# Last expert's down-projection weight split moved into idle gate/up buffers, plus a guard around the spare-block loop

A Trainium2 kernel in raw Bass, reviewed for correctness before it was run.

## The reference

~~~python
import math
import jax, jax.numpy as jnp
from jax import lax
import numpy as np
D_MODEL = 1024
BATCH = 1
SEQ = 1024
DEPTH = 1
D_MIX = D_MODEL
ATTN_WIDTH = D_MIX // 2
CONV_WIDTH = D_MIX - ATTN_WIDTH
DV = 128
N_ATTN_HEADS = ATTN_WIDTH // DV
DK = DV // 2
ROT_DIM = DK // 4
ROPE_THETA = 500000.0
Q_COLS = N_ATTN_HEADS * 2 * DK
K_COLS = N_ATTN_HEADS * 2 * DK
V_COLS = N_ATTN_HEADS * DV
IN_COLS = Q_COLS + K_COLS + V_COLS + 3 * CONV_WIDTH
CONV_K = 3
Q_BLOCK = 128
NORM_EPS = 1e-6
N_GROUPS = 4
EXPERTS_PER_GROUP = 8
N_EXPERTS = N_GROUPS * EXPERTS_PER_GROUP
TOP_K = 2
D_FF_EXPERT = D_MODEL // 2
MOE_BLOCK = 256
kernel_name = "hymba_diffattn_shortconv_hiermoe"
def rms_norm(x, gain, eps=NORM_EPS):
    xf = x.astype(jnp.float32)
    y = xf * lax.rsqrt(jnp.mean(xf * xf, axis=-1, keepdims=True) + eps)
    return (y * gain.astype(jnp.float32)).astype(x.dtype)
def partial_rotary(t, positions):
    half = ROT_DIM // 2
    freqs = ROPE_THETA ** (-jnp.arange(0, ROT_DIM, 2, dtype=jnp.float32) / ROT_DIM)
    ang = positions.astype(jnp.float32)[..., None] * freqs
    cos = jnp.cos(ang)[:, :, None, None, :]
    sin = jnp.sin(ang)[:, :, None, None, :]
    tf = t.astype(jnp.float32)
    t1, t2, rest = tf[..., :half], tf[..., half:ROT_DIM], tf[..., ROT_DIM:]
    out = jnp.concatenate([t1 * cos - t2 * sin, t2 * cos + t1 * sin, rest], axis=-1)
    return out.astype(t.dtype)
def diff_attention(q, k, v, lam, lambda_init, subln_gain):
    bsz, seq = q.shape[0], q.shape[1]
    scale = DK ** -0.5
    outs = []
    for i in range(seq // Q_BLOCK):
        q0 = i * Q_BLOCK
        end = q0 + Q_BLOCK
        qb = q[:, q0:end]
        kb = k[:, :end]
        vb = v[:, :end]
        s = jnp.einsum('bqhmd,bkhmd->bhmqk', qb, kb).astype(jnp.float32) * scale
        mask = jnp.arange(end)[None, :] <= (q0 + jnp.arange(Q_BLOCK))[:, None]
        s = jnp.where(mask, s, -jnp.inf)
        p = jax.nn.softmax(s, axis=-1)
        a = p[:, :, 0] - lam * p[:, :, 1]
        outs.append(jnp.einsum('bhqk,bkhd->bqhd', a.astype(v.dtype), vb))
    o = jnp.concatenate(outs, axis=1)
    o = rms_norm(o, subln_gain) * (1.0 - lambda_init)
    return o.reshape(bsz, seq, N_ATTN_HEADS * DV)
def short_conv(cb, cc, cu, conv_w, out_gain):
    y = cc * cu
    yp = jnp.pad(y, ((0, 0), (CONV_K - 1, 0), (0, 0)))
    seq = y.shape[1]
    z = sum(conv_w[j] * yp[:, j:j + seq] for j in range(CONV_K))
    return rms_norm(cb * z, out_gain)
def hier_moe(h, w_group_router, w_expert_router, w_gate, w_up, w_down):
    bsz, seq, d = h.shape
    xf = h.reshape(-1, d)
    n_tok = xf.shape[0]
    g_logits = (xf @ w_group_router).astype(jnp.float32)
    g_prob = jax.nn.softmax(g_logits, axis=-1)
    g_sel = jnp.argmax(g_logits, axis=-1)
    g_gate = jnp.take_along_axis(g_prob, g_sel[:, None], axis=-1)
    e_logits = jnp.einsum('nd,gde->nge', xf, w_expert_router).astype(jnp.float32)
    e_sel = jnp.take_along_axis(e_logits, g_sel[:, None, None], axis=1)[:, 0]
    top_v, top_i = lax.top_k(e_sel, TOP_K)
    weights = jax.nn.softmax(top_v, axis=-1) * g_gate
    expert_id = g_sel[:, None] * EXPERTS_PER_GROUP + top_i
    n_assign = n_tok * TOP_K
    flat_e = expert_id.reshape(-1)
    flat_w = weights.reshape(-1)
    flat_t = jnp.repeat(jnp.arange(n_tok, dtype=jnp.int32), TOP_K)
    order = jnp.argsort(flat_e)
    se, st, sw = flat_e[order], flat_t[order], flat_w[order]
    counts = jnp.bincount(flat_e, length=N_EXPERTS)
    starts = jnp.cumsum(counts) - counts
    padded = ((counts + MOE_BLOCK - 1) // MOE_BLOCK) * MOE_BLOCK
    pad_ends = jnp.cumsum(padded)
    pad_starts = pad_ends - padded
    dest = pad_starts[se] + (jnp.arange(n_assign) - starts[se])
    n_blocks = -(-n_assign // MOE_BLOCK) + N_EXPERTS
    rows = jnp.zeros((n_blocks * MOE_BLOCK, d), xf.dtype).at[dest].set(xf[st])
    block_start = jnp.arange(n_blocks) * MOE_BLOCK
    block_e = jnp.minimum(jnp.sum(pad_ends[None, :] <= block_start[:, None], axis=1), N_EXPERTS - 1)
    def expert_block(args):
        xb, e = args
        return (jax.nn.silu(xb @ w_gate[e]) * (xb @ w_up[e])) @ w_down[e]
    out_rows = lax.map(expert_block, (rows.reshape(n_blocks, MOE_BLOCK, d), block_e))
    out_rows = out_rows.reshape(n_blocks * MOE_BLOCK, d)
    y_assign = out_rows[dest] * sw[:, None].astype(out_rows.dtype)
    y = jax.ops.segment_sum(y_assign, st, num_segments=n_tok)
    return y.reshape(bsz, seq, d)
def setup_inputs(seed: int = 0) -> dict:
    key = jax.random.key(seed)
    ks = jax.random.split(key, 24)
    f32 = jnp.float32
    def nrm(k, shape, scale):
        return jax.random.normal(k, shape, f32) * scale
    def gain(k, shape):
        return 1.0 + 0.02 * jax.random.normal(k, shape, f32)
    x = jax.random.normal(ks[0], (BATCH, SEQ, D_MODEL), f32)
    offsets = jax.random.randint(ks[1], (BATCH, 1), 0, 1024, dtype=jnp.int32)
    positions = (offsets + jnp.arange(SEQ, dtype=jnp.int32)[None, :]).astype(jnp.int32)
    return {
        "x": x,
        "positions": positions,
        "attn_norm_gain": gain(ks[2], (DEPTH, D_MODEL)),
        "w_in": nrm(ks[3], (DEPTH, D_MODEL, IN_COLS), D_MODEL ** -0.5),
        "q_norm_gain": gain(ks[4], (DEPTH, DK)),
        "k_norm_gain": gain(ks[5], (DEPTH, DK)),
        "lambda_q1": nrm(ks[6], (DEPTH, DK), 0.1),
        "lambda_k1": nrm(ks[7], (DEPTH, DK), 0.1),
        "lambda_q2": nrm(ks[8], (DEPTH, DK), 0.1),
        "lambda_k2": nrm(ks[9], (DEPTH, DK), 0.1),
        "subln_gain": gain(ks[10], (DEPTH, DV)),
        "conv_w": nrm(ks[11], (DEPTH, CONV_K, CONV_WIDTH), CONV_K ** -0.5),
        "conv_out_gain": gain(ks[12], (DEPTH, CONV_WIDTH)),
        "w_out": nrm(ks[13], (DEPTH, D_MIX, D_MODEL), D_MIX ** -0.5),
        "ffn_norm_gain": gain(ks[14], (DEPTH, D_MODEL)),
        "w_group_router": nrm(ks[15], (DEPTH, D_MODEL, N_GROUPS), D_MODEL ** -0.5),
        "w_expert_router": nrm(ks[16], (DEPTH, N_GROUPS, D_MODEL, EXPERTS_PER_GROUP), D_MODEL ** -0.5),
        "w_gate": nrm(ks[17], (DEPTH, N_EXPERTS, D_MODEL, D_FF_EXPERT), D_MODEL ** -0.5),
        "w_up": nrm(ks[18], (DEPTH, N_EXPERTS, D_MODEL, D_FF_EXPERT), D_MODEL ** -0.5),
        "w_down": nrm(ks[19], (DEPTH, N_EXPERTS, D_FF_EXPERT, D_MODEL), D_FF_EXPERT ** -0.5),
    }
def reference(x, positions, attn_norm_gain, w_in, q_norm_gain, k_norm_gain,
              lambda_q1, lambda_k1, lambda_q2, lambda_k2, subln_gain, conv_w,
              conv_out_gain, w_out, ffn_norm_gain, w_group_router, w_expert_router,
              w_gate, w_up, w_down):
    bsz, seq, _ = x.shape
    splits = [Q_COLS, Q_COLS + K_COLS, Q_COLS + K_COLS + V_COLS,
              Q_COLS + K_COLS + V_COLS + CONV_WIDTH,
              Q_COLS + K_COLS + V_COLS + 2 * CONV_WIDTH]
    for l in range(DEPTH):
        lambda_init = 0.8 - 0.6 * math.exp(-0.3 * l)
        hn = rms_norm(x, attn_norm_gain[l])
        proj = hn @ w_in[l]
        q, k, v, cb, cc, cu = jnp.split(proj, splits, axis=-1)
        q = q.reshape(bsz, seq, N_ATTN_HEADS, 2, DK)
        k = k.reshape(bsz, seq, N_ATTN_HEADS, 2, DK)
        v = v.reshape(bsz, seq, N_ATTN_HEADS, DV)
        q = partial_rotary(rms_norm(q, q_norm_gain[l]), positions)
        k = partial_rotary(rms_norm(k, k_norm_gain[l]), positions)
        lam = (jnp.exp(jnp.sum(lambda_q1[l].astype(jnp.float32) * lambda_k1[l].astype(jnp.float32)))
               - jnp.exp(jnp.sum(lambda_q2[l].astype(jnp.float32) * lambda_k2[l].astype(jnp.float32)))
               + lambda_init)
        attn_o = diff_attention(q, k, v, lam, lambda_init, subln_gain[l])
        conv_o = short_conv(cb, cc, cu, conv_w[l], conv_out_gain[l])
        x = x + jnp.concatenate([attn_o, conv_o], axis=-1) @ w_out[l]
        hn2 = rms_norm(x, ffn_norm_gain[l])
        x = x + hier_moe(hn2, w_group_router[l], w_expert_router[l],
                         w_gate[l], w_up[l], w_down[l])
    return x
_drawn_inputs = setup_inputs
def setup_inputs(seed=0):
    import zlib
    import numpy as np
    out = dict(_drawn_inputs(seed))
    spreads = {}
    factors = {'q_norm_gain': 3.172,
     'k_norm_gain': 3.496,
     'lambda_q1': 2.882,
     'lambda_k2': 6.07,
     'subln_gain': 11.991,
     'conv_out_gain': 10.747,
     'ffn_norm_gain': 6.108}
    for name, (base, spread) in spreads.items():
        noise = np.random.default_rng([zlib.crc32(name.encode()), seed]).standard_normal(out[name].shape)
        drawn = base * np.exp(spread * noise) if base else spread * noise
        out[name] = __import__('jax').numpy.asarray(drawn.astype(out[name].dtype))
    for name, factor in factors.items():
        out[name] = (out[name] * factor).astype(out[name].dtype)
    return out
~~~

## The kernel before

This version passed the check below.

Parts that the change does not touch are left out, as marked.

~~~python
from contextlib import ExitStack
import concourse.bass as bass
from concourse import mybir
F32 = mybir.dt.float32
F32R = mybir.dt.float32r
BF16 = mybir.dt.bfloat16
U32 = mybir.dt.uint32
I32 = mybir.dt.int32
ALU = mybir.AluOpType
ACT = mybir.ActivationFunctionType
AX = mybir.AxisListType
P = 128
T = 1024
D = 1024
NT = T // P
KC = D // P
HEADS = 4
DV = 128
DK = 64
PIECES = 4
CONV = 512
CT = CONV // P
ROT = 16
THETA = 500000.0
EPS = 1e-6
GROUPS = 4
PER_GROUP = 8
E = GROUPS * PER_GROUP
FF = 512
FC = FF // P
TOP_K = 2
COL_Q, COL_K, COL_V, COL_B, COL_C, COL_U = 0, 512, 1024, 1536, 2048, 2560
LAMBDA_INIT = 0.2
MASKED = -1e30
SLOTS = 96
MORE = (T - 1) // SLOTS
SPARE = (T * TOP_K - E) // SLOTS
BLOCKS = E + SPARE
NO_TOKEN = T
KB = 1024
class Shared:
    pass
class Order:
    def __init__(self, eng, sem):
        self.eng, self.sem, self.n, self.start, self.i, self.steps = eng, sem, 0, 0, None, 0
    def value(self, n):
# ... lines 47 to 51 left out
    def wait(self, n):
        self.eng.wait_ge(self.sem, self.value(n))
    def then(self, ins):
        self.wait(self.mark(ins))
# ... lines 56 to 60 left out
def layer_kernel(nc, x, positions, attn_norm_gain, w_in, q_norm_gain, k_norm_gain, lambda_q1,
# ... lines 62 to 65 left out
    with ctx:
        base = nc.sbuf_base
        slab = 207 * KB
        ctx.enter_context(nc.sbuf_tensor("slab", [P, slab], mybir.dt.uint8))
# ... lines 70 to 72 left out
        ps = ctx.enter_context(nc.psum_tensor("banks", [P, 8, 512], F32))
        def sem(name):
            return ctx.enter_context(nc.semaphore(name))
        xn2_rows = nc.dram_tensor("xn2_rows", [T, D], F32, kind="Internal").ap()
# ... lines 77 to 217 left out
        with nc.Block() as block:
# ... lines 219 to 268 left out
            def _(act):
# ... lines 270 to 277 left out
                for t in range(NT):
# ... lines 279 to 284 left out
                    if t in (4, 5):
                        act.wait_ge(z_raw_in[t - 4], 16)
                        act.copy(z_hi[t - 4][:], z_raw[t - 4][:]).then_inc(z_hi_ready[t - 4], 1)
            @block.vector
            def _(dve):
# ... lines 290 to 344 left out
        def round_q(act, n):
            act.copy(piece(q_hi, n), piece(q_raw, n).rearrange("p c j n -> p c (j n)")).then_inc(q_hi_ready, 1)
        def low_q(pool, n, count):
            pool.wait_ge(q_hi_ready, count)
            pool.tensor_tensor(piece(q_lo, n), piece(q_raw, n).rearrange("p c j n -> p c (j n)"),
                               piece(q_hi, n).bitcast(F32), ALU.subtract).then_inc(q_lo_ready, 1)
        with nc.Block() as block:
# ... lines 352 to 360 left out
            def _(act):
                def copy_c(m):
                    act.wait_ge(z_multiplied[0], m + 2)
                    act.wait_ge(cu_ready, m + 1)
                    act.copy(c_sb[:], ps[:, 0:2, :]).then_inc(c_copied, 1)
                with act.Fori(0, CT - 1) as m:
                    copy_c(m)
                    for s in range(2):
                        act.wait_ge(z_raw_in[s], m * 16 + 32)
                        act.wait_ge(z_multiplied[s], m + 2)
                        act.copy(z_hi[s][:], z_raw[s][:]).then_inc(z_hi_ready[s], 1)
                copy_c(CT - 1)
                act.wait_ge(q_in, 48)
# ... lines 374 to 390 left out
            def _(dve):
# ... lines 392 to 399 left out
                ROUND = 12582912.0
                TWO_PI = (6.28125, 1.93500518798828125e-3, 3.0199159819567e-7)
# ... lines 402 to 463 left out
        lo_ready = [sem(f"lo_ready{k}") for k in range(6)]
        def load_gate_up(eng, e, b, q, done=None):
            slot = raw[b][q][:].rearrange("p (g c n) -> p g c n", g=2, c=2)
            for g, w in enumerate((w_gate, w_up)):
                rows_of = w[0, bass.ds(e, 1)].rearrange("a (p c) n -> p (a c) n", c=KC)
                eng.dma_start(slot[:, g, :, :], rows_of[:, 2 * q:2 * q + 2, :]).then_inc(done or loaded[b][q], 16)
        def load_down(eng, e, b, q, done=None):
            rows_of = w_down[0, bass.ds(e, 1)].rearrange("a (p c) n -> p (a c) n", c=FC)
            eng.dma_start(raw[b][4 + q][:].rearrange("p (c n) -> p c n", c=2),
# ... lines 473 to 507 left out
        experts(nc, sem, s)
def low_half(nc, dve, t, hi_ready, hi, lo, ps, ready):
    b = t % 2
    dve.wait_ge(hi_ready, t + 1)
    cols = slice(t * P, (t + 1) * P)
    dve.tensor_tensor(lo[:, :, cols].rearrange("p (a c) q -> p a c q", a=2),
                      ps[:, 2 * b:2 * b + 2, :].rearrange("p a (c q) -> p a c q", q=P),
                      hi[:, :, cols].bitcast(F32).rearrange("p (a c) q -> p a c q", a=2),
                      ALU.subtract).then_inc(ready, 1)
def product_T(pe, ps, bank, w_hi, w_lo, xT_hi, xT_lo):
    for half in range(2):
        cols = slice(half * 512, (half + 1) * 512)
# ... lines 520 to 532 left out
def heads(nc, sem, s):
# ... lines 534 to 562 left out
    def bank_cols(b, n):
        return ps[:, b:b + 2, :].rearrange("p a n -> p (a n)")[:, 0:n]
    def another(eng, h):
        return eng.If(h < HEADS - 1)
    def score_cols(m, n):
        return bank_cols(2 + 2 * m, n)
    with nc.Block() as block:
# ... lines 570 to 581 left out
        def _(act):
            own = Order(act, act_steps)
            with act.Fori(0, HEADS) as h:
                own.enter(h, NT)
                for i in range(NT + 1):
                    if i < NT:
# ... lines 588 to 590 left out
                        act.activation(s.qk_sq[:], ps[:, 2 + i % 4, 0:256].rearrange("p (g d) -> p g d", g=4),
                                       ACT.Square, scale=DK ** -0.5).then_inc(qk_squared, 1)
                        act.copy(s.v_sb[:, i, :], ps[:, 2 + i % 4, 256:384]).then_inc(v_copied, 1)
                    if i == 1:
                        act.wait_ge(s.b_in, h * 16 + 16)
                        act.wait_ge(bz_used, h * 2 + 2)
                        act.copy(s.b_hi[:], s.b_raw[:]).then_inc(s.b_hi_ready, 1)
                    if i >= 1:
                        b, cols = (i - 1) % 2, slice((i - 1) * P, i * P)
                        act.wait_ge(turned, h * NT + i)
                        act.copy(s.q_stack[:, :, cols], ps[:, 6 + b, 0:256].rearrange("p (m q) -> p m q", m=2)).then_inc(stack_hi, 1)
                        act.copy(s.k_hi[:, :, cols], ps[:, 6 + b, 256:512].rearrange("p (m q) -> p m q", m=2)).then_inc(stack_hi, 1)
                for step in range(NT + 4):
                    t = step - 2
                    if 0 <= t < NT:
                        act.wait_ge(maps_turned, h * NT + (t + 1))
                        if t >= 2:
                            act.wait_ge(pv_done, h * NT + (t - 1))
                        act.copy(s.mapsT[t % 2][:, 0:t + 1, :], bank_cols(6, (t + 1) * P).rearrange("p (k q) -> p k q", q=P)).then_inc(mapsT_copied, 1)
                    if step < NT:
                        n = (step + 1) * P
# ... lines 612 to 747 left out
        def _(pe):
            for primed in (b_multiplied, exp_done[0], exp_done[1], oT_copied):
                pe.sem_inc(primed, 1)
            with pe.Fori(0, HEADS) as h:
# ... lines 752 to 772 left out
                for step in range(NT + 4):
# ... lines 774 to 814 left out
                    if NT <= step < NT + 2:
                        with another(pe, h):
# ... lines 817 to 819 left out
                            s.project(pe, h + 1, step - NT)
            pe.nop()
def mix_out(nc, sem, s):
    ps = s.ps
# ... lines 824 to 846 left out
    pool_steps = sem("pool_steps_mix")
    def turns(eng, turn):
        with eng.Fori(0, (NT - 2) // 2) as j:
            for b in range(2):
                turn(j * 2 + b, j + b, b, True)
        turn(NT - 2, (NT - 1) // 2, 0, True)
        turn(NT - 1, None, 1, False)
    with nc.Block() as block:
        @block.sync
        def _(sp):
# ... lines 857 to 860 left out
            def turn(t, half, b, more):
# ... lines 862 to 864 left out
                sp.dma_start(s.xn2_rows[bass.ds(t * P, P), :], s.hn[b][:].rearrange("p c q -> p (c q)")).then_inc(hn_stored, 16)
                if not isinstance(t, int):
                    sp.dma_start(s.x_again[b][:], s.x_rows[bass.ds(t * P + 2 * P, P), :]).then_inc(xa_in[b], 16)
                sp.wait_ge(h_stored, t * 16 + 16)
                sp.wait_ge(hn_stored, t * 16 + 16)
                sp.sem_inc(stored, 1)
            with sp.Fori(0, (NT - 2) // 2) as j:
                for b in range(2):
                    turn(j * 2 + b, j + b, b, True)
# ... lines 874 to 881 left out
        def _(pool):
# ... lines 883 to 889 left out
            pool.tensor_tensor(s.rstd_c[:], s.rstd_c[:], s.neg_half[:], ALU.pow).then_inc(conv_rstd, 1)
            with pool.Fori(0, NT // 2) as j:
                own.enter(j, 2)
                for b in range(2):
# ... lines 894 to 898 left out
        def _(act):
            def round_mix(t, b):
                act.copy(s.m_hi[b][:], s.mixT[:, :, bass.ds(t * P, P)]).then_inc(m_hi_ready, 1)
            round_mix(0, 0)
            act.wait_ge(s.wo_in, 32)
            for k in range(KC):
                act.copy(s.wo_hi[:, k, :], s.wo_raw[:, k, :]).then_inc(wo_hi_ready, 1)
            round_mix(1, 1)
            def turn(t, half, b, more):
                if not isinstance(t, int):
                    act.wait_ge(product_done, t * 2 + 2)
                    round_mix(t + 2, b)
# ... lines 911 to 915 left out
                act.wait_ge(routed, t + 1)
                act.copy(s.hnT[:].rearrange("p (a c) q -> p a (c q)", a=2), ps[:, 4:6, :]).then_inc(hnT_copied, 1)
                act.wait_ge(routed, t + 2)
                act.copy(s.logitsT[:, bass.ds(t * P, P)], ps[0:GROUPS + E, 6, 0:P]).then_inc(logits_copied, 1)
            turns(act, turn)
            act.wait_ge(routed, NT + 2)
            act.copy(s.logits[:], ps[:, 6, 0:NT * (GROUPS + E)].rearrange("p (t g) -> p t g", t=NT)).then_inc(logits_copied, 1)
        @block.vector
        def _(dve):
# ... lines 925 to 949 left out
            def turn(t, half, b, more):
                if not isinstance(t, int):
                    low_mix(t + 2, b)
                dve.wait_ge(h_rstd_ready, t + 1)
# ... lines 954 to 961 left out
        def _(pe):
            def part(t, b, n):
                for k in range(4 * n, 4 * n + 4):
                    first, last = k == 4 * n, k == 4 * n + 3
                    if isinstance(t, int) and t == 0:
                        pe.wait_ge(wo_lo_ready, k + 1)
                    for half in range(2):
# ... lines 969 to 1007 left out
def place(at, rooms, name, shape, dtype=F32):
    n = 1
    for d in shape[1:]:
        n *= d
    size = -(-n * (2 if dtype == BF16 else 4) // 32) / 32
    room = [r for r in rooms if r[0] + size <= r[1]][0]
    room[0] += size
    return at(name, room[0] - size, shape, dtype)
def route(nc, sem, s):
    ps = s.ps
# ... lines 1018 to 1025 left out
    L = s.logits
    rooms = [[160.0, 166.0], [168.5, 194.0], [195.0, 201.0]]
    def tile(name, shape, dtype=F32):
        return place(s.at, rooms, name, shape, dtype)
    gl = tile("gl", [P, NT, GROUPS])
    gtmp = tile("gtmp", [P, NT, GROUPS])
# ... lines 1032 to 1041 left out
    iota_e, iota_r, tok, weight, slot, own_e, cnt = s.iota_e, s.iota_r, s.tok, s.weight, s.slot, s.own_e, s.cnt
    with nc.Block() as block:
        @block.sync
        def _(sp):
# ... lines 1046 to 1052 left out
        def _(pool):
# ... lines 1054 to 1058 left out
            iota(iota_r[:], [[1, SLOTS]], 0)
            iota(s.iota_b[:], [[1, SPARE]], 0)
            iota(s.full[:], [[SLOTS, MORE]], SLOTS)
            pool.memset(s.ones_e[:], 1.0).then_inc(iotas, 1)
            for b in range(2):
                pool.memset(s.rows[b][:], 0.0).then_inc(iotas, 1)
            for k in (2, 3, 0):
                pool.wait_ge(s.hi_ready[k], 1)
                pool.tensor_tensor(s.w_lo[0][k][:], s.raw[0][k][:], s.w_hi[k][:].bitcast(F32),
                                   ALU.subtract).then_inc(s.lo_ready[k], 1)
        @block.scalar
        def _(act):
            def split_hi(k):
                act.wait_ge(s.loaded[0][k], 32 if k < 4 else 16)
                act.copy(s.w_hi[k][:], s.raw[0][k][:]).then_inc(s.hi_ready[k], 1)
            split_hi(2)
            act.wait_ge(shifted, 1)
            act.activation(gl[:], gl[:], ACT.Exp).then_inc(group_exp, 1)
            act.wait_ge(top_diff, 1)
            act.activation(stat[5][:], stat[5][:], ACT.Exp).then_inc(top_exp, 1)
            for k in (3, 0, 1, 4, 5):
                split_hi(k)
        @block.vector
        def _(dve):
# ... lines 1083 to 1137 left out
        def _(pe):
            pe.wait_ge(chosen, 1)
            for t in range(NT):
                for b in range(t + 1):
                    pe.matmul(ps[:, 0, t * E:(t + 1) * E], s.before_b[:] if b == t else s.ones_b[:], mask[:, b, :],
                              start=(b == 0), stop=(b == t))
            for t in range(NT):
# ... lines 1145 to 1152 left out
def spare_rooms(s):
# ... lines 1154 to 1158 left out
    x.starts = place(s.at, rooms, "starts", [P, E])
    x.passed = place(s.at, rooms, "passed", [P, SPARE, E])
    x.spare_f = place(s.at, rooms, "spare_f", [P, SPARE])
    x.which = place(s.at, rooms, "which", [P, TOP_K * NT, E])
    x.first = place(s.at, rooms, "first", [P, TOP_K * NT])
# ... lines 1164 to 1166 left out
    x.in_slot = place(s.at, rooms, "in_slot_s", [P, TOP_K * NT, SLOTS])
    x.in_block = place(s.at, rooms, "in_block", [P, TOP_K * NT, SPARE])
    x.entry = place(s.at, rooms, "entry_s", [P, TOP_K * NT, 2, SPARE])
    x.table_f = place(s.at, rooms, "table_s", [SLOTS, 2, SPARE])
    return x
def spare_places(dve, do, s, x):
    mul, add, sub = ALU.mult, ALU.add, ALU.subtract
# ... lines 1174 to 1179 left out
    do(dve.tensor_copy(s.spare_n[:], x.ends[:, E - 1:E]))
    do(dve.tensor_tensor(x.passed[:], row(x.ends[:], SPARE, E), col(s.iota_b[:], SPARE, E), ALU.is_le))
    do(dve.reduce_sum(x.spare_f[:], x.passed[:], axis=AX.X))
    do(dve.tensor_scalar(s.spare_e[:], x.spare_f[:], E - 1.0, None, ALU.min))
# ... lines 1184 to 1199 left out
def spare_parts(dve, do, s, x):
# ... lines 1201 to 1204 left out
    do(dve.tensor_tensor(x.in_slot[:], col(flat(s.slot[:]), n, SLOTS), s.iota_r[:].unsqueeze(1).to_broadcast([P, n, SLOTS]), eq))
    do(dve.tensor_tensor(x.in_block[:], col(x.first[:], n, SPARE), s.iota_b[:].unsqueeze(1).to_broadcast([P, n, SPARE]), eq))
    for k in range(TOP_K):
        part = slice(k * NT, (k + 1) * NT)
        do(dve.tensor_tensor(x.entry[:, part, 0, :], x.in_block[:, part, :], col(s.tok[:], NT, SPARE), mul))
    do(dve.tensor_tensor(x.entry[:, :, 1, :], x.in_block[:], col(flat(s.weight[:]), n, SPARE), mul))
def spare_columns(dve, do, s, x):
    do(dve.tensor_copy(x.table_f[:], s.ps[0:SLOTS, 7, 0:2 * SPARE].rearrange("p (a b) -> p a b", a=2)))
    do(dve.tensor_scalar(s.table[:, E:, 0], x.table_f[:, 0, :], float(NO_TOKEN), None, ALU.add))
    do(dve.tensor_copy(s.table[:, E:, 1].bitcast(F32), x.table_f[:, 1, :]))
def experts(nc, sem, s):
    ps = s.ps
    used = [sem(f"used{k}") for k in range(6)]
    rows_in = [sem(f"rows_in{b}") for b in range(2)]
    scattered = sem("scattered")
# ... lines 1220 to 1222 left out
    scatter_idx = sem("scatter_idx")
    rows_turned = sem("rows_turned")
    rT_hi_ready = sem("rT_hi_ready")
    rT_lo_ready = sem("rT_lo_ready")
    gated = sem("gated")
    silu_ready = sem("silu_ready")
    weight_ready = sem("weight_ready")
    hid_ready = sem("hid_ready")
    hid_turned = sem("hid_turned")
    hT_hi_ready = sem("hT_hi_ready")
    hT_lo_ready = sem("hT_lo_ready")
    down_done = sem("down_done")
    y_ready = [sem(f"y_ready{n}") for n in range(2)]
    spare_steps = sem("spare_steps")
    sp_tab = spare_rooms(s)
    def has(e):
        return not isinstance(e, int) or 0 <= e < E
    def after(eng, semaphore, e, step=1):
        if not isinstance(e, int) or e >= 0:
            eng.wait_ge(semaphore, (e + 1) * step)
    def turns(turn):
        def run(eng):
            for e in range(-2, 2):
                turn(e, e % 2, e // 2)
            with eng.Fori(0, (E - 4) // 2) as j:
                for b in range(2):
                    turn(j * 2 + (b + 2), b, j + 1)
            for e in range(E - 2, E + 2):
                turn(e, e % 2, e // 2)
        return run
    def rows_loaded(eng, e, b, h, k):
        if has(e + k):
            eng.wait_ge(rows_in[(b + k) % 2], (h + (b + k) // 2 + 1) * 16)
    def split_hi(act, e, b, h, d, k):
        if has(e + d) and not (isinstance(e, int) and e + d == 0):
            act.wait_ge(s.loaded[(b + d) % 2][k], (h + (b + d) // 2 + 1) * (32 if k < 4 else 16))
            after(act, used[k], e + (d - 1))
            act.copy(s.w_hi[k][:], s.raw[(b + d) % 2][k][:]).then_inc(s.hi_ready[k], 1)
    def split_lo(eng, e, b, d, k):
        if has(e + d) and not (isinstance(e, int) and e + d == 0 and k in (0, 2, 3)):
            after(eng, s.hi_ready[k], e + d)
            eng.tensor_tensor(s.w_lo[(b + d) % 2][k][:], s.raw[(b + d) % 2][k][:], s.w_hi[k][:].bitcast(F32),
                              ALU.subtract).then_inc(s.lo_ready[k], 1)
    banks45 = ps[:, 4:6, :].rearrange("p a (c q) -> p a c q", q=P)[:, :, :, 0:SLOTS]
    as_banks = lambda a: a.rearrange("p (a c) q -> p a c q", a=2)
    with nc.Block() as block:
        @block.sync
        def _(sp):
            def turn(e, b, h):
                for q in range(4):
                    after(sp, used[q], e - 1)
                    s.load_gate_up(sp, e + 1, 1 - b, q)
                for q in range(2):
                    after(sp, used[4 + q], e - 2)
                    s.load_down(sp, e, b, q)
            for q in range(4):
                sp.wait_ge(used[q], 1)
                s.load_gate_up(sp, 2, 0, q)
            with sp.Fori(0, (E - 4) // 2) as j:
                for b in range(2):
                    turn(j * 2 + (b + 2), b, None)
            turn(E - 2, 0, None)
            for q in range(2):
                after(sp, used[4 + q], E - 3)
                s.load_down(sp, E - 1, 1, q)
        @block.gpsimd
        def _(pool):
            last_row = pool.to_reg(T - 1)
            pool.sem_inc(y_free, 2)
            def turn(e, b, h):
                if has(e + 2):
                    after(pool, gather_idx, e + 2)
                    after(pool, rows_turned, e)
                    pool.sem_inc(waited, 1)
                    pool.indirect_dma_start(
                        out=s.rows[b][:].rearrange("p c q -> p (c q)"), out_offset=None, in_=s.xn2_rows,
                        in_offset=bass.IndirectOffsetOnAxis(ap=s.idx_g[b][:, 0:1], axis=0),
                        bounds_check=last_row, oob_is_err=False).then_inc(rows_in[b], 16)
                if has(e - 2):
                    after(pool, scatter_idx, e - 2)
                    for n in range(2):
                        after(pool, y_ready[n], e - 2)
                    pool.sem_inc(waited, 1)
                    pool.indirect_dma_start(
                        out=s.out_rows, out_offset=bass.IndirectOffsetOnAxis(ap=s.idx_s[b][:, 0:1], axis=0),
                        in_=s.y_sb[b][:], in_offset=None, bounds_check=last_row, oob_is_err=False,
                        compute_op=ALU.add).then_inc(scattered, 16)
                split_lo(pool, e, b, -1, 5)
                if has(e - 2):
                    after(pool, scattered, e - 2, 16)
                    pool.sem_inc(y_free, 1)
            turns(turn)(pool)
            after(pool, scattered, E - 1, 16)
        @block.scalar
        def _(act):
            def turn(e, b, h):
                if has(e - 2):
                    after(act, down_done, e - 2)
                    act.wait_ge(y_free, e - 1)
                    act.copy(s.y_sb[b][:, 0:512], ps[0:SLOTS, 2, :]).then_inc(y_ready[0], 1)
                split_hi(act, e, b, h, -1, 4)
                split_hi(act, e, b, h, 1, 0)
                split_hi(act, e, b, h, -1, 5)
                if has(e - 1):
                    after(act, hid_turned, e - 1)
                    after(act, down_done, e - 2)
                    act.copy(s.hidT_hi[:], ps[:, 6, :].rearrange("p (c q) -> p c q", q=P)[:, :, 0:SLOTS]).then_inc(hT_hi_ready, 1)
                split_hi(act, e, b, h, 1, 1)
                split_hi(act, e, b, h, 1, 2)
                if has(e + 1):
                    after(act, rows_turned, e + 1)
                    after(act, gated, e - 1)
                    act.copy(as_banks(s.rT_hi[1 - b][:]), banks45).then_inc(rT_hi_ready, 1)
                split_hi(act, e, b, h, 1, 3)
                if has(e):
                    after(act, gated, e)
                    after(act, hid_ready, e - 1)
                    act.activation(s.silu[:], ps[0:SLOTS, 0, :], ACT.Silu).then_inc(silu_ready, 1)
            turns(turn)(act)
        @block.vector
        def _(dve):
            own = Order(dve, spare_steps)
            def turn(e, b, h):
                if isinstance(e, int) and e == 1:
                    dve.wait_ge(s.table_summed, 2)
                    spare_columns(dve, own.then, s, sp_tab)
                if has(e - 2):
                    after(dve, down_done, e - 2)
                    dve.wait_ge(y_free, e - 1)
                    dve.tensor_copy(s.idx_s[b][:], s.table[:, bass.ds(e - 2, 1), 0]).then_inc(scatter_idx, 1)
                    dve.tensor_copy(s.y_sb[b][:, 512:1024], ps[0:SLOTS, 3, :]).then_inc(y_ready[1], 1)
                if has(e + 2):
                    rows_loaded(dve, e, b, h, 0)
                    dve.tensor_copy(s.idx_g[b][:], s.table[:, bass.ds(e + 2, 1), 0]).then_inc(gather_idx, 1)
                if isinstance(e, int) and e == -1:
                    spare_places(dve, own.then, s, sp_tab)
                if isinstance(e, int) and e == 0:
                    spare_choices(dve, own.then, s, sp_tab)
                    spare_parts(dve, own.then, s, sp_tab)
                    dve.sem_inc(s.table_parts, 1)
                split_lo(dve, e, b, -1, 4)
                split_lo(dve, e, b, 1, 0)
                if has(e - 1):
                    after(dve, hT_hi_ready, e - 1)
                    dve.tensor_tensor(s.hidT_lo[:], ps[:, 6, :].rearrange("p (c q) -> p c q", q=P)[:, :, 0:SLOTS],
                                      s.hidT_hi[:].bitcast(F32), ALU.subtract).then_inc(hT_lo_ready, 1)
                split_lo(dve, e, b, 1, 1)
                split_lo(dve, e, b, 1, 2)
                if has(e + 1):
                    after(dve, rT_hi_ready, e + 1)
                    dve.tensor_tensor(as_banks(s.rT_lo[1 - b][:]), banks45, as_banks(s.rT_hi[1 - b][:]).bitcast(F32),
                                      ALU.subtract).then_inc(rT_lo_ready, 1)
                split_lo(dve, e, b, 1, 3)
                if has(e):
                    after(dve, hid_ready, e - 2)
                    dve.tensor_copy(s.w_slot[b][:], s.table[:, bass.ds(e, 1), 1].bitcast(F32)).then_inc(weight_ready, 1)
                    after(dve, silu_ready, e)
                    after(dve, weight_ready, e)
                    after(dve, hid_turned, e - 2)
                    dve.scalar_tensor_tensor(s.hid[b][:].rearrange("s c p -> s p c"),
                                             s.silu[:].rearrange("s (p c) -> s p c", c=FC), s.w_slot[b][:],
                                             ps[0:SLOTS, 1, :].rearrange("s (p c) -> s p c", c=FC),
                                             ALU.mult, ALU.mult).then_inc(hid_ready, 1)
            turns(turn)(dve)
        @block.tensor
        def _(pe):
            def gate_up(e, b, q):
                if not has(e):
                    return
                if q == 0:
                    after(pe, rT_lo_ready, e)
                    after(pe, hid_ready, e - 1)
                after(pe, s.lo_ready[q], e)
                hi = s.w_hi[q][:].rearrange("p (g c n) -> p g c n", g=2, c=2)
                lo = s.w_lo[b][q][:].rearrange("p (g c n) -> p g c n", g=2, c=2)
                for c2 in range(2):
                    c = 2 * q + c2
                    for g in range(2):
                        pe.matmul(ps[0:SLOTS, g, :], s.rT_hi[b][:, c, :], hi[:, g, c2, :], start=(c == 0), stop=False)
                    for g in range(2):
                        pe.matmul(ps[0:SLOTS, g, :], s.rT_hi[b][:, c, :], lo[:, g, c2, :], start=False, stop=False)
                    for g in range(2):
                        ins = pe.matmul(ps[0:SLOTS, g, :], s.rT_lo[b][:, c, :], hi[:, g, c2, :], start=False, stop=(c == KC - 1))
                ins.then_inc(used[q], 1)
                if q == 3:
                    pe.wait_ge(used[q], (e + 1))
                    pe.sem_inc(gated, 1)
            def down(e, b, q):
                if not has(e):
                    return
                if q == 0:
                    after(pe, hT_lo_ready, e)
                    for n in range(2):
                        after(pe, y_ready[n], e - 1)
                after(pe, s.lo_ready[4 + q], e)
                hi = s.w_hi[4 + q][:].rearrange("p (c n) -> p c n", c=2)
                lo = s.w_lo[b][4 + q][:].rearrange("p (c n) -> p c n", c=2)
                for c2 in range(2):
                    c = 2 * q + c2
                    for n in range(2):
                        pe.matmul(ps[0:SLOTS, 2 + n, :], s.hidT_hi[:, c, :], hi[:, c2, n * 512:(n + 1) * 512], start=(c == 0), stop=False)
                    for n in range(2):
                        pe.matmul(ps[0:SLOTS, 2 + n, :], s.hidT_hi[:, c, :], lo[:, c2, n * 512:(n + 1) * 512], start=False, stop=False)
                    for n in range(2):
                        ins = pe.matmul(ps[0:SLOTS, 2 + n, :], s.hidT_lo[:, c, :], hi[:, c2, n * 512:(n + 1) * 512], start=False, stop=(c == FC - 1))
                ins.then_inc(used[4 + q], 1)
                if q == 1:
                    pe.wait_ge(used[4 + q], (e + 1))
                    pe.sem_inc(down_done, 1)
            def turn(e, b, h):
                gate_up(e, b, 0)
                gate_up(e, b, 1)
                if has(e - 1):
                    after(pe, hid_ready, e - 1)
                    after(pe, hT_lo_ready, e - 2)
                    for c in range(FC):
                        ins = pe.transpose(ps[:, 6, c * P:c * P + SLOTS], s.hid[1 - b][:, c, :], s.ident[0:SLOTS, 0:SLOTS])
                    ins.then_inc(hid_turned, 1)
                gate_up(e, b, 2)
                if has(e + 1):
                    rows_loaded(pe, e, b, h, 1)
                    after(pe, rT_lo_ready, e)
                    for c in range(KC):
                        ins = pe.transpose(ps[:, 4 + c // 4, (c % 4) * P:(c % 4) * P + SLOTS], s.rows[1 - b][:, c, :], s.ident[0:SLOTS, 0:SLOTS])
                    ins.then_inc(rows_turned, 1)
                gate_up(e, b, 3)
                if isinstance(e, int) and e == 0:
                    pe.wait_ge(s.table_parts, 2)
                    for j in range(TOP_K * NT):
                        ins = pe.matmul(ps[0:SLOTS, 7, 0:2 * SPARE], sp_tab.in_slot[:, j, :],
                                        sp_tab.entry[:, j, :, :].rearrange("p a b -> p (a b)"),
                                        start=(j == 0), stop=(j == TOP_K * NT - 1))
                    ins.then_inc(s.table_summed, 1)
                down(e - 1, 1 - b, 0)
                down(e - 1, 1 - b, 1)
            turns(turn)(pe)
    x = Shared()
    x.scattered, x.gather_idx, x.waited, x.rows_in, x.y_ready = scattered, gather_idx, waited, rows_in, y_ready
    x.gated, x.silu_ready, x.weight_ready, x.rows_turned, x.rT_hi_ready = gated, silu_ready, weight_ready, rows_turned, rT_hi_ready
    x.hid_ready, x.hid_turned, x.hT_hi_ready, x.down_done = hid_ready, hid_turned, hT_hi_ready, down_done
    spare_blocks(nc, s, x)
def spare_blocks(nc, s, x):
    ps = s.ps
    def each(eng, body):
        n = eng.value_load(s.spare_n[0:1, 0:1], min_val=0, max_val=SPARE)
        with eng.Fori(0, SPARE) as i:
            with eng.If(n > i):
                body(i)
        eng.nop()
    def before_done(eng, i):
        eng.wait_ge(x.scattered, i * 16 + E * 16)
    with nc.Block() as block:
        @block.sync
        def _(sp):
            def body(i):
                before_done(sp, i)
                e = sp.value_load(s.spare_e[0:1, bass.ds(i, 1)], min_val=0, max_val=E - 1)
                for q in range(4):
                    s.load_gate_up(sp, e, 0, q)
                for q in range(2):
                    s.load_down(sp, e, 0, q)
            each(sp, body)
        @block.gpsimd
        def _(pool):
            last_row = pool.to_reg(T - 1)
            def body(i):
                pool.wait_ge(x.gather_idx, i + (E + 1))
                pool.sem_inc(x.waited, 1)
                pool.indirect_dma_start(
                    out=s.rows[0][:].rearrange("p c q -> p (c q)"), out_offset=None, in_=s.xn2_rows,
                    in_offset=bass.IndirectOffsetOnAxis(ap=s.idx_g[0][:, 0:1], axis=0),
                    bounds_check=last_row, oob_is_err=False).then_inc(x.rows_in[0], 16)
                pool.wait_ge(x.y_ready[0], i + (E + 1))
                pool.sem_inc(x.waited, 1)
                pool.indirect_dma_start(
                    out=s.out_rows, out_offset=bass.IndirectOffsetOnAxis(ap=s.idx_g[0][:, 0:1], axis=0),
                    in_=s.y_sb[0][:], in_offset=None, bounds_check=last_row, oob_is_err=False,
                    compute_op=ALU.add).then_inc(x.scattered, 16)
                before_done(pool, i + 1)
            each(pool, body)
        @block.scalar
        def _(act):
            def body(i):
                act.wait_ge(x.gated, i + (E + 1))
                act.activation(s.silu[:], ps[0:SLOTS, 0, :], ACT.Silu).then_inc(x.silu_ready, 1)
            each(act, body)
        @block.vector
        def _(dve):
            def body(i):
                before_done(dve, i)
                dve.tensor_copy(s.idx_g[0][:], s.table[:, bass.ds(i + E, 1), 0]).then_inc(x.gather_idx, 1)
# ... lines 1514 to 1526 left out
                dve.tensor_copy(s.y_sb[0][:].rearrange("p (a n) -> p a n", a=2), ps[0:SLOTS, 2:4, :]).then_inc(x.y_ready[0], 1)
            each(dve, body)
        @block.tensor
        def _(pe):
            def body(i):
                pe.wait_ge(x.rows_in[0], i * 16 + 16 * (E // 2 + 1))
                for c in range(KC):
# ... lines 1534 to 1536 left out
                for c in range(KC):
                    pe.wait_ge(s.loaded[0][c // 2], i * 32 + 32 * (E // 2 + 1))
                    w = s.raw[0][c // 2][:].rearrange("p (g c n) -> p g c n", g=2, c=2)
                    for g in range(2):
                        ins = pe.matmul(ps[0:SLOTS, g, :], s.spare_xT[:, c, :], w[:, g, c % 2, :], start=(c == 0), stop=(c == KC - 1))
# ... lines 1542 to 1547 left out
                for c in range(FC):
                    pe.wait_ge(s.loaded[0][4 + c // 2], i * 16 + 16 * (E // 2 + 1))
                    w = s.raw[0][4 + c // 2][:].rearrange("p (c n) -> p c n", c=2)
                    for n in range(2):
                        ins = pe.matmul(ps[0:SLOTS, 2 + n, :], s.spare_hT[:, c, :], w[:, c % 2, n * 512:(n + 1) * 512],
                                        start=(c == 0), stop=(c == FC - 1))
                ins.then_inc(x.down_done, 1)
            each(pe, body)
_INS = ["x", "positions", "attn_norm_gain", "w_in", "q_norm_gain", "k_norm_gain", "lambda_q1",
        "lambda_k1", "lambda_q2", "lambda_k2", "subln_gain", "conv_w", "conv_out_gain", "w_out",
        "ffn_norm_gain", "w_group_router", "w_expert_router", "w_gate", "w_up", "w_down"]
def kernel(**inputs):
    import numpy as _np
    import concourse.bacc as _bacc
    from concourse import mybir as _mybir
    from concourse.bass_utils import run_bass_kernel_spmd as _run
    nc = _bacc.Bacc("TRN2", target_bir_lowering=False, num_devices=1)
    arrays, args = {}, []
    for name in _INS:
        a = _np.ascontiguousarray(inputs[name])
        arrays[f"in_{name}"] = a
        args.append(nc.dram_tensor(f"in_{name}", a.shape, _mybir.dt.from_np(a.dtype), kind="ExternalInput").ap())
    args.append(nc.dram_tensor("out_0", (1, T, D), _mybir.dt.float32, kind="ExternalOutput").ap())
    layer_kernel(nc, *args)
    r = _run(nc, [arrays], core_ids=[0])
    return r.results[0]["out_0"]
~~~

## The change

For the last expert, `w_hi[0]` and `w_hi[1]` are idle once its gate and up products are done. The high halves of its two down-weight pieces go there, so they need not wait for the previous expert's down product to release `w_hi[4]` and `w_hi[5]`. ACT and DVE do this split at the head of turn E, with DVE also taking piece 5 from Pool, which shortens the tail of the expert pipeline. The spare-block loop is also wrapped in `If(n > 0)`, so that it is skipped when there are no spare blocks.

~~~diff
--- before.py
+++ after.py
@@ -1252,17 +1252,24 @@
         return run
     def rows_loaded(eng, e, b, h, k):
         if has(e + k):
             eng.wait_ge(rows_in[(b + k) % 2], (h + (b + k) // 2 + 1) * 16)
+    def last_down(e, k):
+        return isinstance(e, int) and e == E - 1 and k >= 4
+    def hi_of(e, k):
+        return s.w_hi[k - 4] if last_down(e, k) else s.w_hi[k]
     def split_hi(act, e, b, h, d, k):
         if has(e + d) and not (isinstance(e, int) and e + d == 0):
             act.wait_ge(s.loaded[(b + d) % 2][k], (h + (b + d) // 2 + 1) * (32 if k < 4 else 16))
-            after(act, used[k], e + (d - 1))
-            act.copy(s.w_hi[k][:], s.raw[(b + d) % 2][k][:]).then_inc(s.hi_ready[k], 1)
+            if last_down(e + d, k):
+                act.wait_ge(used[k - 4], E)
+            else:
+                after(act, used[k], e + (d - 1))
+            act.copy(hi_of(e + d, k)[:], s.raw[(b + d) % 2][k][:]).then_inc(s.hi_ready[k], 1)
     def split_lo(eng, e, b, d, k):
         if has(e + d) and not (isinstance(e, int) and e + d == 0 and k in (0, 2, 3)):
             after(eng, s.hi_ready[k], e + d)
-            eng.tensor_tensor(s.w_lo[(b + d) % 2][k][:], s.raw[(b + d) % 2][k][:], s.w_hi[k][:].bitcast(F32),
+            eng.tensor_tensor(s.w_lo[(b + d) % 2][k][:], s.raw[(b + d) % 2][k][:], hi_of(e + d, k)[:].bitcast(F32),
                               ALU.subtract).then_inc(s.lo_ready[k], 1)
     banks45 = ps[:, 4:6, :].rearrange("p a (c q) -> p a c q", q=P)[:, :, :, 0:SLOTS]
     as_banks = lambda a: a.rearrange("p (a c) q -> p a c q", a=2)
     with nc.Block() as block:
@@ -1306,24 +1313,29 @@
                     pool.indirect_dma_start(
                         out=s.out_rows, out_offset=bass.IndirectOffsetOnAxis(ap=s.idx_s[b][:, 0:1], axis=0),
                         in_=s.y_sb[b][:], in_offset=None, bounds_check=last_row, oob_is_err=False,
                         compute_op=ALU.add).then_inc(scattered, 16)
-                split_lo(pool, e, b, -1, 5)
+                if not last_down(e - 1, 5):
+                    split_lo(pool, e, b, -1, 5)
                 if has(e - 2):
                     after(pool, scattered, e - 2, 16)
                     pool.sem_inc(y_free, 1)
             turns(turn)(pool)
             after(pool, scattered, E - 1, 16)
         @block.scalar
         def _(act):
             def turn(e, b, h):
+                if last_down(e - 1, 4):
+                    split_hi(act, e, b, h, -1, 4)
+                    split_hi(act, e, b, h, -1, 5)
                 if has(e - 2):
                     after(act, down_done, e - 2)
                     act.wait_ge(y_free, e - 1)
                     act.copy(s.y_sb[b][:, 0:512], ps[0:SLOTS, 2, :]).then_inc(y_ready[0], 1)
-                split_hi(act, e, b, h, -1, 4)
-                split_hi(act, e, b, h, 1, 0)
-                split_hi(act, e, b, h, -1, 5)
+                if not last_down(e - 1, 4):
+                    split_hi(act, e, b, h, -1, 4)
+                    split_hi(act, e, b, h, 1, 0)
+                    split_hi(act, e, b, h, -1, 5)
                 if has(e - 1):
                     after(act, hid_turned, e - 1)
                     after(act, down_done, e - 2)
                     act.copy(s.hidT_hi[:], ps[:, 6, :].rearrange("p (c q) -> p c q", q=P)[:, :, 0:SLOTS]).then_inc(hT_hi_ready, 1)
@@ -1345,8 +1357,11 @@
             def turn(e, b, h):
                 if isinstance(e, int) and e == 1:
                     dve.wait_ge(s.table_summed, 2)
                     spare_columns(dve, own.then, s, sp_tab)
+                if last_down(e - 1, 4):
+                    split_lo(dve, e, b, -1, 4)
+                    split_lo(dve, e, b, -1, 5)
                 if has(e - 2):
                     after(dve, down_done, e - 2)
                     dve.wait_ge(y_free, e - 1)
                     dve.tensor_copy(s.idx_s[b][:], s.table[:, bass.ds(e - 2, 1), 0]).then_inc(scatter_idx, 1)
@@ -1359,9 +1374,10 @@
                 if isinstance(e, int) and e == 0:
                     spare_choices(dve, own.then, s, sp_tab)
                     spare_parts(dve, own.then, s, sp_tab)
                     dve.sem_inc(s.table_parts, 1)
-                split_lo(dve, e, b, -1, 4)
+                if not last_down(e - 1, 4):
+                    split_lo(dve, e, b, -1, 4)
                 split_lo(dve, e, b, 1, 0)
                 if has(e - 1):
                     after(dve, hT_hi_ready, e - 1)
                     dve.tensor_tensor(s.hidT_lo[:], ps[:, 6, :].rearrange("p (c q) -> p c q", q=P)[:, :, 0:SLOTS],
@@ -1414,9 +1430,9 @@
                     after(pe, hT_lo_ready, e)
                     for n in range(2):
                         after(pe, y_ready[n], e - 1)
                 after(pe, s.lo_ready[4 + q], e)
-                hi = s.w_hi[4 + q][:].rearrange("p (c n) -> p c n", c=2)
+                hi = hi_of(e, 4 + q)[:].rearrange("p (c n) -> p c n", c=2)
                 lo = s.w_lo[b][4 + q][:].rearrange("p (c n) -> p c n", c=2)
                 for c2 in range(2):
                     c = 2 * q + c2
                     for n in range(2):
@@ -1464,11 +1480,13 @@
 def spare_blocks(nc, s, x):
     ps = s.ps
     def each(eng, body):
         n = eng.value_load(s.spare_n[0:1, 0:1], min_val=0, max_val=SPARE)
-        with eng.Fori(0, SPARE) as i:
-            with eng.If(n > i):
-                body(i)
+        with eng.If(n > 0):
+            with eng.Fori(0, SPARE) as i:
+                with eng.If(n > i):
+                    body(i)
+            eng.nop()
         eng.nop()
     def before_done(eng, i):
         eng.wait_ge(x.scattered, i * 16 + E * 16)
     with nc.Block() as block:
~~~

## The check

The check is the build for the chip, then a run in the instruction-level simulator with its race detector on. The run must end, and the outputs must be finite and agree with the reference within bounds. The ways it can end:

A. it passes
B. a data race: two accesses to the same memory (SBUF, PSUM or DRAM) that nothing orders, a PSUM bank conflict among them
C. a semaphore race: a wait that different increments can meet, or an increment or clear that is not ordered with a wait and can change what the wait sees
D. deadlock or hang: instructions wait on each other for ever, whether the build finds the cycle, the simulator stops, or the run times out
E. NaN or inf turns up in an output or on the way
F. wrong values: finite, but they differ from the reference by more than the check allows
G. a read of memory that was never written or still holds another tile's data, or an access out of bounds
H. the build refuses the kernel: no space, an operand or instruction that the hardware rules do not allow, or a check of the builder such as low-precision accumulation
I. the chip stops the program with an error

## The review, before the run

The special path runs only in turn e = 32 (b = 0, h = 16), where `last_down(31, k)` is true. Inside `Fori`, `e` is not an int, so nothing changes there.

**Shapes.** A gate/up piece is g·c·n = 2·2·512 = 2048 columns and a down piece is 2·1024 = 2048. `hi_of(e, 4 + q)` therefore rearranges cleanly. Safe.

**Overwriting `w_hi[0]` and `w_hi[1]`.** ACT waits `used[k - 4] >= 32`, which only `gate_up(31, k - 4)` can produce. DVE's earlier read of the same buffer is covered too, because PE waited `lo_ready[q] >= 32` before those matmuls. Safe.

**`raw[1][4..5]` loaded.** The count is (16 − 1 + 1)·16 = 256, the sixteenth odd expert. Safe.

**`w_lo[1][4..5]` reused.** The last reader is `down(29)`. ACT and DVE both waited `down_done` for expert 29 in turn 31. Safe.

**`hi_ready[4..5]`.** ACT is the only incrementer, with one increment per expert, so 32 means expert 31. Safe.

**Deadlock.** Turn 32's new waits need `gate_up(31)` and the expert 31 load. SP gates that load on `used[4 + q] >= 30`. PE's `down(30)` needs only turn 31 work from ACT, DVE and Pool. There is no cycle.

**PSUM.** Banks and their guards are unchanged; the y copies still follow `down_done`.

**Spare loop.** All engines read the same `spare_n` and take the same branch, and the loop body is unchanged. The spare path reads `raw[0]`, not `w_hi`. A `Fori` nested in an `If` is a small build risk.

**`lo_ready[5]`.** This deserves the least trust. Until now Pool alone incremented it in this block, through `split_lo(pool, e, b, -1, 5)`, once per expert. Expert 30's increment (the 31st) still comes from Pool in turn 31. Expert 31's (the 32nd) now comes from DVE through `split_lo(dve, e, b, -1, 5)` at the head of turn 32. PE waits for 31 in `down(30, 1)` and for 32 in `down(31, 1)`.

The question is whether anything puts DVE's increment after Pool's, or after PE's wait for 31.
- DVE waits `hi_ready[5] >= 32`.
- ACT reaches 32 after `loaded[1][5] >= 256`, `used[0] >= 32` and `used[1] >= 32`.
- The loads need `used[5] >= 30`, which is expert 29.
- `gate_up(31)` precedes `down(30)` in PE's turn 31, so it says nothing about `lo_ready[5]` reaching 31.
- DVE's own turn 31 needs `silu_ready` for 31, hence `gated` for 31, which also precedes `down(30)`.
- `y_free >= 30` in turn 31 covers Pool only through the end of its turn 29.

No edge leads from Pool's turn 31 subtraction to DVE's turn 32 subtraction. Pool may still be waiting on the scatter of expert 28 when DVE increments. The count would then reach 31 through DVE, PE's wait would pass, and `down(30, 1)` would read `w_lo[0][5]` before Pool had written it.

The old `split_hi` wait closed this gap. `used[5] >= 31` meant that `down(30, 1)` had finished, so its wait was long past. The new wait on `used[1]` drops that edge. DVE's wait on `down_done` for 30 would also supply it, but that wait now comes after the split.

`lo_ready[4]` has no such problem, since DVE makes all its increments in program order. The existing code gives ACT and DVE separate semaphores in `y_ready[n]`.

In likely timing Pool finishes well before DVE gets there, so values should come out right and a hang is unlikely. A detector that follows ordering should still object to two unordered incrementers on one counted semaphore when a wait for a lower count, here PE's for 31, can be met through either. It may instead report the dependent read of `w_lo[0][5]` as a data race.

A 0.13, B 0.07, C 0.73, D 0.02, E 0.005, F 0.015, G 0.01, H 0.015, I 0.005

Forecast: C

## The result

The version failed with a semaphore race.

~~~text
SemaphoreRace: DVE (I-3995) increments semaphore 163:lo_ready5 from 31 to 32 and is not ordered after PE (I-4612)'s wait for it >= 31, which can be met by Pool (I-3530) (incremented it to 31) and also by this update: on hardware the wait may pass after either.
~~~

## The repair

A later version passed the same check. Against the failing version:

~~~diff
--- before.py
+++ after.py
@@ -1299,18 +1299,20 @@
             def turn(e, b, h):
                 if has(e + 2):
                     after(pool, gather_idx, e + 2)
                     after(pool, rows_turned, e)
                     pool.sem_inc(waited, 1)
                     pool.indirect_dma_start(
                         out=s.rows[b][:].rearrange("p c q -> p (c q)"), out_offset=None, in_=s.xn2_rows,
                         in_offset=bass.IndirectOffsetOnAxis(ap=s.idx_g[b][:, 0:1], axis=0),
                         bounds_check=last_row, oob_is_err=False).then_inc(rows_in[b], 16)
+                if last_down(e - 1, 5):
+                    split_lo(pool, e, b, -1, 5)
                 if has(e - 2):
                     after(pool, scatter_idx, e - 2)
                     for n in range(2):
                         after(pool, y_ready[n], e - 2)
                     pool.sem_inc(waited, 1)
                     pool.indirect_dma_start(
                         out=s.out_rows, out_offset=bass.IndirectOffsetOnAxis(ap=s.idx_s[b][:, 0:1], axis=0),
                         in_=s.y_sb[b][:], in_offset=None, bounds_check=last_row, oob_is_err=False,
                         compute_op=ALU.add).then_inc(scattered, 16)
@@ -1354,19 +1356,18 @@
         @block.vector
         def _(dve):
             own = Order(dve, spare_steps)
             def turn(e, b, h):
                 if isinstance(e, int) and e == 1:
                     dve.wait_ge(s.table_summed, 2)
                     spare_columns(dve, own.then, s, sp_tab)
                 if last_down(e - 1, 4):
                     split_lo(dve, e, b, -1, 4)
-                    split_lo(dve, e, b, -1, 5)
                 if has(e - 2):
                     after(dve, down_done, e - 2)
                     dve.wait_ge(y_free, e - 1)
                     dve.tensor_copy(s.idx_s[b][:], s.table[:, bass.ds(e - 2, 1), 0]).then_inc(scatter_idx, 1)
                     dve.tensor_copy(s.y_sb[b][:, 512:1024], ps[0:SLOTS, 3, :]).then_inc(y_ready[1], 1)
                 if has(e + 2):
                     rows_loaded(dve, e, b, h, 0)
                     dve.tensor_copy(s.idx_g[b][:], s.table[:, bass.ds(e + 2, 1), 0]).then_inc(gather_idx, 1)
                 if isinstance(e, int) and e == -1:
~~~

## Which parts matter

Each of these was run through the same check:

- only the part of the repair at lines 1308 to 1308 (from `if has(e - 2):`) of the failing version: failed with a semaphore race, as before
- only the part of the repair at lines 1363 to 1363 (from `split_lo(dve, e, b, -1, 5)`) of the failing version: deadlocked ("DeadlockException: Deadlock detected! / simulate(): machine quiescent with 29 timeline(s) still parked — deadlock: /   core 0 I-3542: parked on SemWait { wait: SyncWait { sync_type: semaphore, id: 240, ant_name: Some("scatter_idx"), wait_mode: sem_ge_imm, wait_value: Some(32), wait_reg: None }, receive_overhead_ns: 8 }")

## Why

The fault is that `lo_ready[5]` gets a second incrementer for its last count, and nothing orders that increment after the wait for the count before it.

In turn 32, `last_down(31, 5)` is true. Pool skips its split through `if not last_down(e - 1, 5):`, and DVE runs `split_lo(dve, e, b, -1, 5)` instead. Up to then Pool makes every increment of `lo_ready[5]` in this block, one per expert, so expert n brings it to n + 1.

- Pool's turn 31 splits expert 30 and makes the count 31. This is the Pool update in the message.
- DVE's turn 32 splits expert 31 and makes it 32. This is the DVE update.
- PE's turn 31 calls `down(30, 0)` and `down(30, 1)`. The second runs `after(pe, s.lo_ready[4 + q], e)`, a wait for 31. This is the PE wait.

DVE's split waits only for `hi_ready[5]` to reach 32. ACT grants that after the expert 31 load and `act.wait_ge(used[k - 4], E)`, here `used[1]`. That increment comes from `gate_up(31, 1)`, which stands before `down(30, 1)` in PE's turn 31. DVE's own turn 31 also needs nothing later on PE than `gated` for expert 31.

Pool's turn 31 split is not covered either. DVE's `y_free` wait in turn 31 asks for 30, which Pool reaches at the end of its turn 29. So DVE may increment before Pool has. The count then reaches 31 through DVE, and PE's wait passes without Pool's subtraction. The message gives Pool first and DVE second for this run; the checker objects that the order is not enforced.

Had ACT still waited on `used[5]` for 31, as the version before did, DVE's increment would have come after `down(30, 1)` and hence after its wait. The change removed that edge and moved the increment to another engine together.

The repair has two parts, and the runs show that both are needed.

- Adding Pool's `split_lo(pool, e, b, -1, 5)` alone still fails with a semaphore race. DVE's increment is still there, now beside Pool's own.
- Deleting DVE's split alone deadlocks. In turn 32 Pool skips the split and DVE no longer makes it, so nobody brings `lo_ready[5]` to 32. By the code, PE stops in turn 32 at the wait in `down(31, 1)`, before it increments `down_done` for expert 31. In turn 33 DVE waits for that `down_done` before its `scatter_idx` increment. Pool, also in turn 33, waits for `scatter_idx` at 32, which is the wait printed. This is a missing increment, not a cycle.

With both parts, Pool makes all 32 increments in its own program order. A count of 31 or more then always means that Pool's split for expert 30 is done. This cures the fault; it does not merely silence the check. `w_hi[0]` and `w_hi[1]` still serve as the early targets, and DVE still takes piece 4 early.

The buffer reuse, `hi_of`, ACT's reordering, DVE's early `lo_ready[4]` split and the `If(n > 0)` guard all stay in the passing version, so none of them fails the check by itself. ACT's earlier split matters only in that it dropped the edge named above.

The evidence does not settle whether Pool's split had to move to the head of the turn. Leaving it at its old place after the scatter would also keep a single incrementer (not run). Keeping DVE as the splitter behind a wait for `used[5]` at 31 should also order it, but would give up the early start (not run).

## On a chip

It could do harm: if DVE got ahead of Pool, PE's wait for 31 would pass and `down(30, 1)` could read `w_lo[0][5]` before Pool had written it, giving finite but wrong rows for expert 30. This rests on the code, on the message's "on hardware the wait may pass after either", and on the Trainium skill's "Trainium Architecture — The Big Picture", which says that engines run in parallel and are ordered only by semaphores. No run shows that the timing would actually turn round; the reported run had Pool first.

## The review in hindsight

The review forecast the right letter and the right semaphore. The deciding step was to count who makes the 31st and 32nd increments, then to look for an edge: "No edge leads from Pool's turn 31 subtraction to DVE's turn 32 subtraction." It closed the candidate edges one by one: `used[1]`, `gated` and `y_free`. It also found that DVE's `down_done` wait now stands after the split. The message names the same three parties.

One sentence is loose: "The old `split_hi` wait closed this gap." In the old version Pool was the only incrementer, so there was no gap to close. That wait would have ordered DVE's increment only if it had been kept while the split moved to DVE.

## What to carry to other kernels

When a change moves one piece of work to another engine, list every semaphore that the work increments and see whether the old engine still makes the earlier counts. If two engines now feed one counted semaphore, check that each increment by the new engine is ordered after the old engine's increments for the lower counts, or after the waits for those counts, because a count does not say who made it. Look especially at a wait that the same change weakens to start the work earlier, since it may have been the only such order. When handing the work back, remove the one increment and restore the other together: one half alone left the race, and the other half alone left a wait that was never met.
